# A change to a kernel

A Trainium2 kernel in Tile. Each change is traced through the code before it is run; then its result is given, and at the end why.

## The inputs

From the reference program:

~~~python
D_MODEL = 2048
BATCH = 1
SEQ = 512
DEPTH = 1
CHUNK = 64
N_MIXERS = 4
CONV_KERNEL = 31
LN_EPS = 1e-5
RWKV_HEAD_DIM = 64
RWKV_HEADS = D_MODEL // RWKV_HEAD_DIM
DECAY_LORA = 96
AAA_LORA = 96
GATE_LORA = 256
GN_EPS = 64e-5
SHORT_KERNEL = 3
FOX_HEAD_DIM = 128
FOX_HEADS = D_MODEL // FOX_HEAD_DIM
Q_BLOCK = 128
D_FF = 4 * D_MODEL
RMS_EPS = 1e-6
kernel_name = "hybrid_conformer_rwkv7_shortconv_fox_trunk"
_drawn_inputs = setup_inputs
def setup_inputs(seed: int = 0) -> dict:
    key = jax.random.key(seed)
    ks = iter(jax.random.split(key, 48))
    D = D_MODEL
    nA, nB, nC, nD = (_n_layers_of(m) for m in range(N_MIXERS))
    H, N = RWKV_HEADS, RWKV_HEAD_DIM
    def nrm(shape, scale):
        return jax.random.normal(next(ks), shape, jnp.float32) * scale
    def gain(shape):
        return 1.0 + nrm(shape, 0.02)
    inp = {}
    inp["x"] = nrm((BATCH, SEQ, D), 1.0)
    inp["norm1_g"] = gain((DEPTH, D))
    inp["norm2_g"] = gain((DEPTH, D))
    inp["mlp_w1"] = nrm((DEPTH, D, D_FF), D ** -0.5)
    inp["mlp_w2"] = nrm((DEPTH, D_FF, D), D_FF ** -0.5)
    inp["cc_w_in"] = nrm((nA, D, 2 * D), D ** -0.5)
    inp["cc_b_in"] = nrm((nA, 2 * D), 0.02)
    inp["cc_dw"] = nrm((nA, CONV_KERNEL, D), CONV_KERNEL ** -0.5)
    inp["cc_dw_b"] = nrm((nA, D), 0.02)
    inp["cc_ln_g"] = gain((nA, D))
    inp["cc_ln_b"] = nrm((nA, D), 0.02)
    inp["cc_w_out"] = nrm((nA, D, D), D ** -0.5)
    inp["cc_b_out"] = nrm((nA, D), 0.02)
    inp["rw_mu"] = jax.random.uniform(next(ks), (nB, 6, D), jnp.float32)
    inp["rw_w_rkv"] = nrm((nB, 3, D, D), D ** -0.5)
    inp["rw_w0"] = jax.random.uniform(next(ks), (nB, D), jnp.float32, -6.0, -1.0)
    inp["rw_w1"] = nrm((nB, D, DECAY_LORA), D ** -0.5)
    inp["rw_w2"] = nrm((nB, DECAY_LORA, D), 0.5 * DECAY_LORA ** -0.5)
    inp["rw_a0"] = nrm((nB, D), 0.02)
    inp["rw_a1"] = nrm((nB, D, AAA_LORA), D ** -0.5)
    inp["rw_a2"] = nrm((nB, AAA_LORA, D), AAA_LORA ** -0.5)
    inp["rw_g1"] = nrm((nB, D, GATE_LORA), D ** -0.5)
    inp["rw_g2"] = nrm((nB, GATE_LORA, D), GATE_LORA ** -0.5)
    inp["rw_k_k"] = 0.85 + nrm((nB, D), 0.1)
    inp["rw_k_a"] = 1.0 + nrm((nB, D), 0.1)
    inp["rw_r_k"] = nrm((nB, H, N), 0.1)
    inp["rw_gn_g"] = gain((nB, D))
    inp["rw_gn_b"] = nrm((nB, D), 0.02)
    inp["rw_w_o"] = nrm((nB, D, D), D ** -0.5)
    inp["sc_w_in"] = nrm((nC, D, 3 * D), D ** -0.5)
    inp["sc_conv_w"] = nrm((nC, SHORT_KERNEL, D), SHORT_KERNEL ** -0.5)
    inp["sc_w_out"] = nrm((nC, D, D), D ** -0.5)
    w_qkv = nrm((nD, D, 3 * D), D ** -0.5)
    w_f = nrm((nD, D, FOX_HEADS), 0.1 * D ** -0.5)
    inp["fx_w_qkvf"] = jnp.concatenate([w_qkv, w_f], axis=-1)
    inp["fx_b_f"] = jax.random.uniform(next(ks), (nD, FOX_HEADS), jnp.float32, 1.0, 5.0)
    inp["fx_w_o"] = nrm((nD, D, D), D ** -0.5)
    inp["final_g"] = gain((D,))
    return inp
def setup_inputs(seed=0):
    import zlib
    import numpy as np
    out = dict(_drawn_inputs(seed))
    spreads = {}
    factors = {'norm1_g': 4.382,
     'norm2_g': 3.318,
     'cc_b_in': 4.415,
     'cc_ln_g': 4.163,
     'cc_ln_b': 5.001,
     'cc_b_out': 3.082,
     'final_g': 8.082,
     'cc_dw_b': 6.826}
    for name, (base, spread) in spreads.items():
        noise = np.random.default_rng([zlib.crc32(name.encode()), seed]).standard_normal(out[name].shape)
        drawn = base * np.exp(spread * noise) if base else spread * noise
        out[name] = __import__('jax').numpy.asarray(drawn.astype(out[name].dtype))
    for name, factor in factors.items():
        out[name] = (out[name] * factor).astype(out[name].dtype)
    return out
~~~

## The kernel

This version passes the check below.

~~~python
from contextlib import ExitStack
import numpy as np
import concourse.bacc as bacc
import concourse.bass as bass
import concourse.tile as tile
from concourse import mybir
from concourse._compat import with_exitstack
from concourse.bass_utils import run_bass_kernel_spmd
from concourse.masks import make_identity
F32 = mybir.dt.float32
F32R = mybir.dt.float32r
AF = mybir.ActivationFunctionType
ALU = mybir.AluOpType
PSUM = bass.MemoryType.PSUM
P = 128
T = 512
D = 2048
FF = 8192
NT = D // P
NTOK = T // P
KC = 31
LN_EPS = 1e-5
RMS_EPS = 1e-6
GROUP = 8
NG = FF // P // GROUP
POOL_TAPS = 6
V_G1, V_G2, V_BV, V_BG, V_DWB, V_LNG, V_LNB, V_BOUT = (16 * i for i in range(8))
V_DW = 128
V_END = V_DW + KC * NT
@with_exitstack
def trunk(ctx: ExitStack, tc: tile.TileContext, xT, vec, fg, w_in, w_out, w1, w2a, w2b, out):
    nc = tc.nc
    const = ctx.enter_context(tc.tile_pool(name="const", bufs=1))
    big = ctx.enter_context(tc.tile_pool(name="big", bufs=16))
    wts = ctx.enter_context(tc.tile_pool(name="wts", bufs=4))
    tmp = ctx.enter_context(tc.tile_pool(name="tmp", bufs=2))
    psm = ctx.enter_context(tc.tile_pool(name="psm", bufs=6, space=PSUM))
    psx = ctx.enter_context(tc.tile_pool(name="psx", bufs=2, space=PSUM))
    def bank(tag="mm"):
        return (psm if tag == "mm" else psx).tile([P, 512], F32, tag=tag, name=tag)
    class Stream:
        AHEAD = 4
        def __init__(self, items):
            self.items = items
            self.made = []
        def emit(self):
            src, eng = self.items[len(self.made)]
            raw = wts.tile([P, 1024], F32, tag="raw", name="raw", bufs=4)
            nc.sync.dma_start(out=raw, in_=src)
            hi = wts.tile([P, 1024], F32R, tag="wh", name="wh")
            lo = wts.tile([P, 1024], F32R, tag="wl", name="wl")
            nc.scalar.copy(out=hi, in_=raw)
            eng.tensor_tensor(out=lo, in0=raw, in1=hi.bitcast(F32), op=ALU.subtract)
            self.made.append((hi, lo))
        def get(self, i):
            while len(self.made) < min(i + 1 + self.AHEAD, len(self.items)):
                self.emit()
            return self.made[i]
    items = []
    for j in range(NT):
        items += [(w_in[j, c], nc.gpsimd if j > 1 or c == 3 else nc.vector) for c in range(4)]
    for q in range(4):
        items += [(w_out[q, c], nc.gpsimd) for c in range(8)]
    for g in range(NG):
        items += [(w1[g * GROUP + f, c], nc.gpsimd if c else nc.vector) for f in range(GROUP) for c in range(2)]
        if g < NG - 1:
            items += [(w2a[g, n, c], nc.gpsimd if c % 2 else nc.vector) for n in range(4) for c in range(4)]
        else:
            items += [(w2a[g, n, c], nc.gpsimd if c % 2 else nc.vector) for n in range(4) for c in range(2)]
    stream = Stream(items)
    cursor = [0]
    def chunk():
        got = stream.get(cursor[0])
        cursor[0] += 1
        return got
    v = const.tile([P, V_END], F32, name="v")
    nc.scalar.dma_start(out=v[:, :V_DW], in_=vec[:, :V_DW])
    def col(base, j):
        return v[:, base + j : base + j + 1]
    ident = const.tile([P, P], F32, name="ident")
    ones = const.tile([P, P], F32, name="ones")
    nc.vector.memset(ones, 1.0)
    mean1 = const.tile([P, P], F32, name="mean1")
    nc.vector.memset(mean1, 1.0 / P)
    eps_rms = const.tile([P, 1], F32, name="eps_rms")
    nc.vector.memset(eps_rms, RMS_EPS)
    eps_ln = const.tile([P, 1], F32, name="eps_ln")
    nc.vector.memset(eps_ln, LN_EPS)
    NU = 3
    us = [const.tile([P, KC - 1 + T], F32, name=f"u{i}") for i in range(NU)]
    for u in us:
        nc.vector.memset(u[:, : KC - 1], 0.0)
    def inv_sqrt(var, eps_tile, eps, n):
        s = tmp.tile([P, n], F32, tag="st", name="s", bufs=12)
        nc.scalar.activation(out=s, in_=var, func=AF.Sqrt, bias=eps_tile, scale=1.0)
        y = tmp.tile([P, n], F32, tag="st", name="y", bufs=12)
        nc.vector.reciprocal(out=y, in_=s)
        ve = tmp.tile([P, n], F32, tag="st", name="ve", bufs=12)
        nc.vector.tensor_scalar(out=ve, in0=var, scalar1=eps, scalar2=-0.5, op0=ALU.add, op1=ALU.mult)
        yy = tmp.tile([P, n], F32, tag="st", name="yy", bufs=12)
        nc.vector.tensor_tensor(out=yy, in0=y, in1=y, op=ALU.mult)
        nc.vector.tensor_tensor(out=yy, in0=yy, in1=ve, op=ALU.mult)
        r = tmp.tile([P, n], F32, tag="st", name="r", bufs=12)
        nc.vector.scalar_tensor_tensor(out=r, in0=yy, scalar=1.5, in1=y, op0=ALU.add, op1=ALU.mult)
        return r
    def col_sums(dst, acc):
        for b in range(NTOK):
            nc.tensor.matmul(out=dst[:, b : b + 1], lhsT=acc[:, b * P : (b + 1) * P], rhs=ones[:, 0:1], start=True, stop=True)
    def spread(cols):
        diag = tmp.tile([P, NTOK, P], F32, tag="row", name="diag", bufs=2)
        nc.vector.tensor_tensor(
            out=diag,
            in0=ident.unsqueeze(1).broadcast_to([P, NTOK, P]),
            in1=cols.unsqueeze(2).broadcast_to([P, NTOK, P]),
            op=ALU.mult,
        )
        ps = bank("ax")
        nc.tensor.matmul(out=ps, lhsT=ones, rhs=diag.rearrange("p b t -> p (b t)"), start=True, stop=True)
        return ps
    def split_scaled(src, g, name):
        hi = big.tile([P, T], F32R, tag="hh", name=f"{name}h")
        lo = big.tile([P, T], F32R, tag="hl", name=f"{name}l")
        nc.scalar.activation(out=hi, in_=src, func=AF.Copy, scale=g)
        nc.vector.scalar_tensor_tensor(out=lo, in0=src, scalar=g, in1=hi.bitcast(F32), op0=ALU.mult, op1=ALU.subtract)
        return hi, lo
    def mm3(ps, w, x, first, last):
        (wh, wl), (xh, xl) = w, x
        nc.tensor.matmul(out=ps, lhsT=wh, rhs=xh, start=first, stop=False)
        nc.tensor.matmul(out=ps, lhsT=wh, rhs=xl, start=False, stop=False)
        nc.tensor.matmul(out=ps, lhsT=wl, rhs=xh, start=False, stop=last)
    acc1 = const.tile([P, T], F32, name="acc1")
    acc2 = const.tile([P, T], F32, name="acc2")
    shift = const.tile([P, T], F32, name="shift")
    xt = [big.tile([P, T], F32, tag="xa", name=f"xt{k}") for k in range(NT)]
    h = [None] * NT
    pvg = [None] * NT
    def in_chunk(j, c):
        if c == 0:
            pvg[j] = (bank(), bank())
        wh, wl = chunk()
        for i in range(4):
            k = 4 * c + i
            for o, ps in zip((0, P), pvg[j]):
                sl = slice(i * 2 * P + o, i * 2 * P + o + P)
                mm3(ps, (wh[:, sl], wl[:, sl]), h[k], k == 0, k == NT - 1)
    def gate(j, row=None):
        pv, pg = pvg[j]
        u = us[j % NU]
        if row is not None:
            tv = tmp.tile([P, T], F32, tag="t", name="tv", bufs=4)
            nc.vector.tensor_tensor(out=tv, in0=row, in1=pv, op=ALU.mult)
            tg = tmp.tile([P, T], F32, tag="t", name="tg", bufs=4)
            nc.vector.tensor_tensor(out=tg, in0=row, in1=pg, op=ALU.mult)
            pv, pg = tv, tg
        sig = tmp.tile([P, T], F32, tag="t", name="sig", bufs=4)
        nc.scalar.activation(out=sig, in_=pg, func=AF.Sigmoid, bias=col(V_BG, j))
        if j > 0:
            sums(j - 1)
        nc.vector.scalar_tensor_tensor(out=u[:, KC - 1 :], in0=pv, scalar=col(V_BV, j), in1=sig, op0=ALU.add, op1=ALU.mult)
    def conv(j, pool_taps):
        u = us[j % NU]
        dj = big.tile([P, T], F32, tag="da", name=f"d{j}")
        def tap(k):
            return u[:, k : k + T], v[:, V_DW + j * KC + k : V_DW + j * KC + k + 1]
        pacc = None
        for k in range(pool_taps):
            a, w = tap(k)
            prod = tmp.tile([P, T], F32, tag="prod", name="prod", bufs=3)
            nc.scalar.activation(out=prod, in_=a, func=AF.Copy, scale=w)
            if k == 0:
                if j == 0:
                    first = prod
                    continue
                first = shift
            if pacc is None:
                pacc = tmp.tile([P, T], F32, tag="pacc", name="pacc")
                nc.gpsimd.tensor_tensor(out=pacc, in0=prod, in1=first, op=ALU.subtract if k == 0 else ALU.add)
            else:
                nc.gpsimd.tensor_tensor(out=pacc, in0=pacc, in1=prod, op=ALU.add)
        ca = [bank("ax"), bank("ax")]
        for n, k in enumerate(range(pool_taps, KC)):
            c = ca[n % 2]
            o = c if k < KC - 1 else dj
            a, w = tap(k)
            if n == 0:
                nc.vector.tensor_scalar(out=o, in0=a, scalar1=w, scalar2=col(V_DWB, j), op0=ALU.mult, op1=ALU.add)
            elif n == 1:
                nc.vector.tensor_scalar(out=o, in0=a, scalar1=w, scalar2=None, op0=ALU.mult)
            else:
                nc.vector.scalar_tensor_tensor(out=o, in0=a, scalar=w, in1=c, op0=ALU.mult, op1=ALU.add)
            if k == KC - 4:
                nc.vector.tensor_tensor(out=c, in0=c, in1=pacc, op=ALU.add)
            yield
        d.append(dj)
        nc.vector.tensor_tensor(out=dj, in0=dj, in1=ca[1 - n % 2], op=ALU.add)
    def sums(j):
        dj = d[j]
        if j == 0:
            ps = bank("ax")
            nc.tensor.matmul(out=ps, lhsT=mean1, rhs=dj, start=True, stop=True)
            nc.scalar.copy(out=shift, in_=ps)
            nc.vector.tensor_tensor(out=dj, in0=dj, in1=shift, op=ALU.subtract)
            nc.gpsimd.tensor_copy(out=acc1, in_=dj)
            nc.scalar.activation(out=acc2, in_=dj, func=AF.Square)
        else:
            nc.gpsimd.tensor_tensor(out=acc1, in0=acc1, in1=dj, op=ALU.add)
            sq = tmp.tile([P, T], F32, tag="t", name="sq", bufs=4)
            nc.scalar.activation(out=sq, in_=dj, func=AF.Square)
            nc.gpsimd.tensor_tensor(out=acc2, in0=acc2, in1=sq, op=ALU.add)
    def run(gen):
        for _ in gen:
            pass
    d = []
    for k in range(NT):
        nc.sync.dma_start(out=xt[k], in_=xT[:, k, :])
        if k % 4 == 0:
            stream.emit()
        h[k] = split_scaled(xt[k], col(V_G1, k), "x")
        if k == 0:
            nc.scalar.activation(out=acc1, in_=xt[k], func=AF.Square)
        else:
            sq = tmp.tile([P, T], F32, tag="t", name="sq", bufs=4)
            if k % 2:
                nc.vector.tensor_tensor(out=sq, in0=xt[k], in1=xt[k], op=ALU.mult)
            else:
                nc.scalar.activation(out=sq, in_=xt[k], func=AF.Square)
            nc.gpsimd.tensor_tensor(out=acc1, in0=acc1, in1=sq, op=ALU.add)
    make_identity(nc, ident)
    nc.sync.dma_start(out=v[:, V_DW:], in_=vec[:, V_DW:])
    for c in range(4):
        in_chunk(0, c)
    in_chunk(1, 0)
    st = bank("ax")
    col_sums(st, acc1)
    ms = tmp.tile([P, NTOK], F32, tag="st", name="ms", bufs=12)
    nc.vector.tensor_scalar(out=ms, in0=st[:, :NTOK], scalar1=1.0 / D, scalar2=None, op0=ALU.mult)
    r1 = spread(inv_sqrt(ms, eps_rms, RMS_EPS, NTOK))
    row1 = tmp.tile([P, T], F32, tag="row", name="row1", bufs=2)
    nc.scalar.copy(out=row1, in_=r1)
    for c in range(1, 4):
        in_chunk(1, c)
    gate(0, row1)
    taps0 = conv(0, 2)
    for k in range(NT):
        t = tmp.tile([P, T], F32, tag="t", name="hn", bufs=4)
        (nc.gpsimd if k % 2 else nc.vector).tensor_tensor(out=t, in0=xt[k], in1=row1, op=ALU.mult)
        h[k] = split_scaled(t, col(V_G1, k), "h")
        next(taps0)
    run(taps0)
    gate(1, row1)
    run(conv(1, POOL_TAPS))
    for j in range(2, NT - 1):
        for c in range(4):
            in_chunk(j, c)
        gate(j)
        if j < NT - 2:
            run(conv(j, POOL_TAPS))
    j = NT - 1
    H = T // 2
    PE_TAPS = (9, 9)
    ACT_TAPS = (6, 6)
    diags = tmp.tile([P, max(PE_TAPS), P], F32, tag="dg", name="dg", bufs=1)
    for n in range(max(PE_TAPS)):
        k = KC - 1 - n
        nc.scalar.activation(out=diags[:, n, :], in_=ident, func=AF.Copy, scale=v[:, V_DW + j * KC + k : V_DW + j * KC + k + 1])
    u = us[j % NU]
    dl = big.tile([P, T], F32, tag="da", name="dl")
    held = None
    class Half:
        def __init__(self, s):
            self.s = s
            self.sl = slice(s * H, (s + 1) * H)
            self.nv, self.np = ACT_TAPS[s], PE_TAPS[s]
        def tap(self, k):
            o = self.s * H + k
            return u[:, o : o + H], v[:, V_DW + j * KC + k : V_DW + j * KC + k + 1]
        def project(self, c):
            if c == 0:
                self.pv, self.pg = bank(), bank()
            wh, wl = held[c]
            for i in range(4):
                k = 4 * c + i
                x = (h[k][0][:, self.sl], h[k][1][:, self.sl])
                for o, ps in ((0, self.pv), (P, self.pg)):
                    sl = slice(i * 2 * P + o, i * 2 * P + o + P)
                    mm3(ps[:, :H], (wh[:, sl], wl[:, sl]), x, k == 0, k == NT - 1)
        def gate(self):
            sig = tmp.tile([P, H], F32, tag="t", name="sig", bufs=4)
            nc.scalar.activation(out=sig, in_=self.pg[:, :H], func=AF.Sigmoid, bias=col(V_BG, j))
            nc.vector.scalar_tensor_tensor(out=u[:, KC - 1 + self.s * H : KC - 1 + (self.s + 1) * H], in0=self.pv[:, :H],
                                           scalar=col(V_BV, j), in1=sig, op0=ALU.add, op1=ALU.mult)
        def act_taps(self, lo, hi):
            for k in range(lo, hi):
                a, w = self.tap(k)
                prod = tmp.tile([P, H], F32, tag="prod", name="prod", bufs=3)
                nc.scalar.activation(out=prod, in_=a, func=AF.Copy, scale=w)
                if k == 0:
                    self.pacc = tmp.tile([P, H], F32, tag="pah", name="pah")
                    nc.gpsimd.tensor_tensor(out=self.pacc, in0=prod, in1=shift[:, self.sl], op=ALU.subtract)
                else:
                    nc.gpsimd.tensor_tensor(out=self.pacc, in0=self.pacc, in1=prod, op=ALU.add)
        def pe_taps(self, lo, hi):
            if lo == 0:
                self.pe = bank()
            for n in range(lo, hi):
                nc.tensor.matmul(out=self.pe[:, :H], lhsT=diags[:, n, :], rhs=self.tap(KC - 1 - n)[0], start=n == 0, stop=n == self.np - 1)
        def dve_taps(self):
            dj = dl[:, self.sl]
            ca = [bank("ax")[:, :H], dj]
            end = KC - self.np
            for n, k in enumerate(range(self.nv, end)):
                c = ca[n % 2]
                a, w = self.tap(k)
                o = c
                if n == 0:
                    nc.vector.tensor_scalar(out=o, in0=a, scalar1=w, scalar2=col(V_DWB, j), op0=ALU.mult, op1=ALU.add)
                elif n == 1:
                    nc.vector.tensor_scalar(out=o, in0=a, scalar1=w, scalar2=None, op0=ALU.mult)
                else:
                    nc.vector.scalar_tensor_tensor(out=o, in0=a, scalar=w, in1=c, op0=ALU.mult, op1=ALU.add)
                yield
            nc.vector.tensor_tensor(out=dj, in0=dj, in1=ca[0], op=ALU.add)
            yield
            nc.vector.tensor_tensor(out=dj, in0=dj, in1=self.pacc, op=ALU.add)
            yield
            nc.vector.tensor_tensor(out=dj, in0=dj, in1=self.pe[:, :H], op=ALU.add)
        def cols(self, base, src, first, last):
            for b in range(2):
                o = b * P + (self.s * H if src.shape[-1] == T else 0)
                nc.tensor.matmul(out=self.st[:, base + b : base + b + 1], lhsT=src[:, o : o + P], rhs=ones[:, 0:1],
                                 start=first and b == 0, stop=last and b == 1)
        def base_sums(self):
            self.st = bank()
            self.cols(0, acc1, True, False)
            self.cols(2, acc2, False, False)
        def square(self):
            self.sq = tmp.tile([P, H], F32, tag="t", name="sq", bufs=4)
            nc.scalar.activation(out=self.sq, in_=dl[:, self.sl], func=AF.Square)
        def small(self, name):
            return tmp.tile([P, 2], F32, tag="st", name=name, bufs=12)
        def moments(self):
            m2 = tmp.tile([P, 4], F32, tag="st", name="m2", bufs=12)
            nc.vector.tensor_scalar(out=m2, in0=self.st[:, :4], scalar1=1.0 / D, scalar2=None, op0=ALU.mult)
            self.m, e2 = m2[:, :2], m2[:, 2:]
            var = self.small("var")
            nc.vector.tensor_tensor(out=var, in0=self.m, in1=self.m, op=ALU.mult)
            nc.vector.tensor_tensor(out=var, in0=e2, in1=var, op=ALU.subtract)
            self.var = self.small("var")
            nc.vector.tensor_scalar(out=self.var, in0=var, scalar1=0.0, scalar2=LN_EPS, op0=ALU.max, op1=ALU.add)
            self.root = self.small("root")
            nc.scalar.activation(out=self.root, in_=self.var, func=AF.Sqrt)
        def diag(self, cols):
            dg = tmp.tile([P, 2, P], F32, tag="row", name="diag", bufs=2)
            nc.vector.tensor_tensor(out=dg, in0=ident.unsqueeze(1).broadcast_to([P, 2, P]),
                                    in1=cols.unsqueeze(2).broadcast_to([P, 2, P]), op=ALU.mult)
            return dg
        def rstd(self):
            y = self.small("y")
            nc.vector.reciprocal(out=y, in_=self.root)
            yy = self.small("yy")
            nc.vector.tensor_tensor(out=yy, in0=y, in1=y, op=ALU.mult)
            nc.vector.scalar_tensor_tensor(out=yy, in0=yy, scalar=-0.5, in1=self.var, op0=ALU.mult, op1=ALU.mult)
            r = self.small("r")
            nc.vector.scalar_tensor_tensor(out=r, in0=yy, scalar=1.5, in1=y, op0=ALU.add, op1=ALU.mult)
            return r
        def put(self, i, dg):
            if i == 0:
                self.rows = bank("ax")
            nc.tensor.matmul(out=self.rows[:, i * H : (i + 1) * H], lhsT=ones, rhs=dg.rearrange("p b t -> p (b t)"), start=True, stop=True)
    vs = []
    def norm(k, halves, lo_eng):
        if len(vs) == k:
            vs.append((big.tile([P, T], F32R, tag="hh", name="vh"), big.tile([P, T], F32R, tag="hl", name="vl")))
        hi, lo = vs[k]
        for f, op in ((0, ALU.subtract), (1, ALU.mult)):
            for x in halves:
                nc.vector.tensor_tensor(out=d[k][:, x.sl], in0=d[k][:, x.sl], in1=x.rows[:, f * H : (f + 1) * H], op=op)
        sl = slice(halves[0].sl.start, halves[-1].sl.stop)
        vj = tmp.tile([P, sl.stop - sl.start], F32, tag="t", name="vj", bufs=4)
        nc.scalar.activation(out=vj, in_=d[k][:, sl], func=AF.Silu, scale=col(V_LNG, k), bias=col(V_LNB, k))
        nc.scalar.copy(out=hi[:, sl], in_=vj)
        lo_eng.tensor_tensor(out=lo[:, sl], in0=vj, in1=hi[:, sl].bitcast(F32), op=ALU.subtract)
    def out_mm(ps, w, k, sl, first):
        wh, wl = w
        hi, lo = vs[k]
        for a, x in ((wh, hi), (wl, hi), (wh, lo)):
            for n in range(4):
                wsl = slice((k % 2) * 512 + n * P, (k % 2) * 512 + (n + 1) * P)
                nc.tensor.matmul(out=ps[n][:, sl], lhsT=a[:, wsl], rhs=x[:, sl], start=first and a is wh and x is hi, stop=k == NT - 1 and x is lo)
    full = slice(0, T)
    with tc.manual_schedule():
        stream.AHEAD = 0
        held = [chunk() for _ in range(4)]
        A, B = Half(0), Half(1)
        c14 = conv(NT - 2, POOL_TAPS)
        for c in range(4):
            A.project(c)
        for _ in range(15):
            next(c14)
        A.gate()
        A.act_taps(0, A.nv)
        run(c14)
        for c in range(4):
            B.project(c)
        sums(NT - 2)
        stream.emit()
        stream.emit()
        ta, tb = A.dve_taps(), B.dve_taps()
        for _ in range(5):
            next(ta)
        B.gate()
        B.act_taps(0, 5)
        A.pe_taps(0, 4)
        A.base_sums()
        A.pe_taps(4, A.np)
        B.pe_taps(0, 4)
        run(ta)
        d.append(dl)
        A.square()
        A.cols(0, dl, False, False)
        B.pe_taps(4, 5)
        A.cols(2, A.sq, False, True)
        B.act_taps(5, B.nv)
        for _ in range(3):
            next(tb)
        A.moments()
        dgm = A.diag(A.m)
        A.put(0, dgm)
        B.base_sums()
        dgr = A.diag(A.rstd())
        A.put(1, dgr)
        B.pe_taps(5, B.np)
        norm(0, (A,), nc.vector)
        for k in range(1, 8):
            norm(k, (A,), nc.gpsimd if k % 2 else nc.vector)
            for _ in range(3):
                next(tb, None)
            if k == 1:
                stream.emit()
            if k == 3:
                stream.emit()
        run(tb)
        wq = [chunk() for _ in range(4)]
        ps = [bank() for _ in range(4)]
        for k in range(8):
            out_mm(ps, wq[k // 2], k, A.sl, k == 0)
        B.square()
        B.cols(0, dl, False, False)
        B.cols(2, B.sq, False, True)
        B.moments()
        dgm = B.diag(B.m)
        B.put(0, dgm)
        dgr = B.diag(B.rstd())
        B.put(1, dgr)
        for k in range(8):
            norm(k, (B,), nc.gpsimd if k % 2 else nc.vector)
            out_mm(ps, wq[k // 2], k, B.sl, False)
            if k % 2:
                stream.emit()
        for k in range(8, NT):
            norm(k, (A, B), nc.vector)
    stream.AHEAD = 4
    h2 = [None] * NT
    for q in range(4):
        if q:
            ps = [bank() for _ in range(4)]
        for c in range(0 if q else 4, 8):
            w = chunk()
            for k in (2 * c, 2 * c + 1):
                out_mm(ps, w, k, full, k == 0)
        for n in range(4):
            j = 4 * q + n
            nc.vector.scalar_tensor_tensor(out=xt[j], in0=ps[n], scalar=col(V_BOUT, j), in1=xt[j], op0=ALU.add, op1=ALU.add)
            if j == 0:
                nc.scalar.activation(out=acc1, in_=xt[j], func=AF.Square)
            else:
                sq = tmp.tile([P, T], F32, tag="t", name="sq", bufs=4)
                nc.scalar.activation(out=sq, in_=xt[j], func=AF.Square)
                nc.gpsimd.tensor_tensor(out=acc1, in0=acc1, in1=sq, op=ALU.add)
    for j in range(NT):
        h2[j] = split_scaled(xt[j], col(V_G2, j), "y")
    acc = []
    row2 = None
    for g in range(NG):
        a = []
        for f in range(GROUP):
            ps = bank()
            for c in range(2):
                wh, wl = chunk()
                for i in range(8):
                    k = 8 * c + i
                    sl = slice(i * P, (i + 1) * P)
                    mm3(ps, (wh[:, sl], wl[:, sl]), h2[k], k == 0, k == NT - 1)
            if row2 is None:
                st = bank("ax")
                col_sums(st, acc1)
                ms = tmp.tile([P, NTOK], F32, tag="st", name="ms", bufs=12)
                nc.vector.tensor_scalar(out=ms, in0=st[:, :NTOK], scalar1=1.0 / D, scalar2=None, op0=ALU.mult)
                r2 = spread(inv_sqrt(ms, eps_rms, RMS_EPS, NTOK))
                row2 = shift
                nc.scalar.copy(out=row2, in_=r2)
            t = tmp.tile([P, T], F32, tag="t", name="relu", bufs=4)
            nc.vector.scalar_tensor_tensor(out=t, in0=ps, scalar=0.0, in1=row2, op0=ALU.max, op1=ALU.mult)
            if g == 0 and f == 0:
                for b in range(NTOK):
                    for n in range(4):
                        x2 = big.tile([P, 512], F32, tag="da", name=f"x2_{b}_{n}")
                        pt = bank("ax")
                        for i in range(4):
                            nc.tensor.transpose(out=pt[:, i * P : (i + 1) * P], in_=xt[4 * n + i][:, b * P : (b + 1) * P], identity=ident)
                        nc.scalar.copy(out=x2, in_=pt)
                        acc.append(x2)
            sq = tmp.tile([P, T], F32, tag="t", name="sq", bufs=4)
            nc.scalar.activation(out=sq, in_=t, func=AF.Square)
            hi = big.tile([P, T], F32R, tag="xa", name="ah")
            lo = big.tile([P, T], F32R, tag="xa", name="al")
            nc.scalar.copy(out=hi, in_=sq)
            nc.vector.tensor_tensor(out=lo, in0=sq, in1=hi.bitcast(F32), op=ALU.subtract)
            a.append((hi, lo))
        last = g == NG - 1
        nk = GROUP // 2 if last else GROUP
        if last:
            wl2 = [[None] * 4 for _ in range(4)]
            for kk in range(4):
                for n in range(4):
                    raw = wts.tile([P, 1024], F32, tag="raw", name="raw", bufs=4)
                    nc.sync.dma_start(out=raw[:, :512], in_=w2b[kk, n])
                    hi = big.tile([P, 512], F32R, tag="hh", name="w2h")
                    lo = big.tile([P, 512], F32R, tag="hl", name="w2l")
                    nc.scalar.copy(out=hi, in_=raw[:, :512])
                    (nc.gpsimd if n % 2 else nc.vector).tensor_tensor(out=lo, in0=raw[:, :512], in1=hi.bitcast(F32), op=ALU.subtract)
                    wl2[kk][n] = (hi, lo)
        for n in range(4):
            ps = [bank() for _ in range(NTOK)]
            for c in range(nk // 2):
                wh, wl = chunk()
                for i in range(2):
                    k = 2 * c + i
                    for b in range(NTOK):
                        bl = slice(b * P, (b + 1) * P)
                        sl = slice(i * 512, (i + 1) * 512)
                        mm3(ps[b], (a[k][0][:, bl], a[k][1][:, bl]), (wh[:, sl], wl[:, sl]), k == 0, k == nk - 1)
            for b in range(NTOK):
                x2 = acc[b * 4 + n]
                nc.vector.tensor_tensor(out=x2, in0=x2, in1=ps[b], op=ALU.add)
    fgt = []
    for i in range(2):
        t = wts.tile([P, 1024], F32, tag="raw", name="fgt", bufs=4)
        nc.scalar.dma_start(out=t, in_=fg[i * 1024 : (i + 1) * 1024].partition_broadcast(P))
        fgt += [t[:, :512], t[:, 512:]]
    for b in range(NTOK):
        bl = slice(b * P, (b + 1) * P)
        ss = tmp.tile([P, 4], F32, tag="st", name="ss", bufs=12)
        outs = []
        for n in range(4):
            ps = bank()
            for kk in range(4):
                ak = a[4 + kk]
                mm3(ps, (ak[0][:, bl], ak[1][:, bl]), wl2[kk][n], kk == 0, kk == 3)
            x3 = acc[b * 4 + n]
            nc.vector.tensor_tensor(out=x3, in0=x3, in1=ps, op=ALU.add)
            sq = tmp.tile([P, T], F32, tag="t", name="sq", bufs=4)
            nc.scalar.activation(out=sq, in_=x3, func=AF.Square, accum_out=ss[:, n : n + 1])
            nc.vector.tensor_tensor(out=x3, in0=x3, in1=fgt[n], op=ALU.mult)
        ms = tmp.tile([P, 1], F32, tag="st", name="ms1", bufs=12)
        nc.vector.tensor_reduce(out=ms, in_=ss, axis=mybir.AxisListType.X, op=ALU.add)
        nc.vector.tensor_scalar(out=ms, in0=ms, scalar1=1.0 / D, scalar2=None, op0=ALU.mult)
        r = inv_sqrt(ms, eps_rms, RMS_EPS, 1)
        for n in range(4):
            x3 = acc[b * 4 + n]
            if n % 2:
                nc.scalar.activation(out=x3, in_=x3, func=AF.Copy, scale=r)
            else:
                nc.vector.tensor_scalar(out=x3, in0=x3, scalar1=r, scalar2=None, op0=ALU.mult)
            nc.sync.dma_start(out=out[bl, n * 512 : (n + 1) * 512], in_=x3)
def _c(a):
    return np.ascontiguousarray(a)
def kernel(x, norm1_g, norm2_g, mlp_w1, mlp_w2, cc_w_in, cc_b_in, cc_dw, cc_dw_b, cc_ln_g, cc_ln_b,
           cc_w_out, cc_b_out, final_g, **unused):
    x, norm1_g, norm2_g, mlp_w1, mlp_w2, cc_w_in, cc_b_in, cc_dw, cc_dw_b, cc_ln_g, cc_ln_b, cc_w_out, cc_b_out, final_g = (
        np.asarray(a) for a in (x, norm1_g, norm2_g, mlp_w1, mlp_w2, cc_w_in, cc_b_in, cc_dw, cc_dw_b, cc_ln_g, cc_ln_b,
                                cc_w_out, cc_b_out, final_g))
    def cols(a):
        return a.reshape(NT, P).T
    arrays = {}
    arrays["xT"] = _c(x[0].T.reshape(NT, P, T).transpose(1, 0, 2))
    dw = cc_dw[0].T.reshape(NT, P, KC).transpose(1, 0, 2).reshape(P, NT * KC)
    arrays["vec"] = _c(np.concatenate([
        cols(norm1_g[0]), cols(norm2_g[0]), cols(cc_b_in[0, :D]), cols(cc_b_in[0, D:]), cols(cc_dw_b[0]),
        cols(cc_ln_g[0]), cols(cc_ln_b[0]), cols(cc_b_out[0]), dw], axis=1))
    arrays["fg"] = _c(final_g)
    wi = cc_w_in[0].reshape(4, 4, P, 2, NT, P)
    arrays["w_in"] = _c(wi.transpose(4, 0, 2, 1, 3, 5).reshape(NT, 4, P, 1024))
    wo = cc_w_out[0].reshape(8, 2, P, 4, 512)
    arrays["w_out"] = _c(wo.transpose(3, 0, 2, 1, 4).reshape(4, 8, P, 1024))
    a1 = mlp_w1[0].reshape(2, 8, P, FF // P, P)
    arrays["w1"] = _c(a1.transpose(3, 0, 2, 1, 4).reshape(FF // P, 2, P, 1024))
    a2 = mlp_w2[0].reshape(NG, 4, 2, P, 4, 512)
    arrays["w2a"] = _c(a2.transpose(0, 4, 1, 3, 2, 5).reshape(NG, 4, 4, P, 1024))
    arrays["w2b"] = _c(mlp_w2[0][-4 * P:].reshape(4, P, 4, 512).transpose(0, 2, 1, 3))
    nc = bacc.Bacc("TRN2", target_bir_lowering=False, num_devices=1, dynamic_dma_scratch_size=1024)
    args = [nc.dram_tensor(f"in_{n}", a.shape, mybir.dt.from_np(a.dtype), kind="ExternalInput").ap() for n, a in arrays.items()]
    out = nc.dram_tensor("out_0", (T, D), F32, kind="ExternalOutput").ap()
    with tile.TileContext(nc) as tc:
        trunk(tc, *args, out)
    r = run_bass_kernel_spmd(nc, [{f"in_{n}": a for n, a in arrays.items()}], core_ids=[0])
    return r.results[0]["out_0"].reshape(1, T, D)
~~~

## The check

Each version is built for the chip and then run in the instruction-level simulator with its race detector on. The run must end, and the outputs must be finite and agree with the reference within bounds. A version can fail by a data race, a semaphore race, a deadlock, NaN or inf, wrong values, a read of memory that it has not written, or a refusal by the build. The simulator fills memory that was never written with NaN and refuses most reads of bytes that still belong to an earlier tile. Tile gives a tile its slot at its first write; tiles of one tag take their slots in the order in which the code first writes them, while other ready work may be reordered; a deadlock over slots is found when the kernel is built.

## Change 1, to the kernel above

~~~diff
--- before.py
+++ after.py
@@ -257,8 +257,8 @@
             run(conv(j, POOL_TAPS))
     j = NT - 1
     H = T // 2
-    PE_TAPS = (9, 9)
-    ACT_TAPS = (6, 6)
+    PE_TAPS = (12, 10)
+    ACT_TAPS = (8, 10)
     diags = tmp.tile([P, max(PE_TAPS), P], F32, tag="dg", name="dg", bufs=1)
     for n in range(max(PE_TAPS)):
         k = KC - 1 - n
@@ -314,15 +314,16 @@
                 o = c
                 if n == 0:
                     nc.vector.tensor_scalar(out=o, in0=a, scalar1=w, scalar2=col(V_DWB, j), op0=ALU.mult, op1=ALU.add)
-                elif n == 1:
+                elif n == 1 and self.s:
                     nc.vector.tensor_scalar(out=o, in0=a, scalar1=w, scalar2=None, op0=ALU.mult)
                 else:
-                    nc.vector.scalar_tensor_tensor(out=o, in0=a, scalar=w, in1=c, op0=ALU.mult, op1=ALU.add)
+                    nc.vector.scalar_tensor_tensor(out=o, in0=a, scalar=w, in1=self.pacc if n == 1 else c, op0=ALU.mult, op1=ALU.add)
                 yield
             nc.vector.tensor_tensor(out=dj, in0=dj, in1=ca[0], op=ALU.add)
             yield
-            nc.vector.tensor_tensor(out=dj, in0=dj, in1=self.pacc, op=ALU.add)
-            yield
+            if self.s:
+                nc.vector.tensor_tensor(out=dj, in0=dj, in1=self.pacc, op=ALU.add)
+                yield
             nc.vector.tensor_tensor(out=dj, in0=dj, in1=self.pe[:, :H], op=ALU.add)
         def cols(self, base, src, first, last):
             for b in range(2):
@@ -349,11 +350,6 @@
             nc.vector.tensor_scalar(out=self.var, in0=var, scalar1=0.0, scalar2=LN_EPS, op0=ALU.max, op1=ALU.add)
             self.root = self.small("root")
             nc.scalar.activation(out=self.root, in_=self.var, func=AF.Sqrt)
-        def diag(self, cols):
-            dg = tmp.tile([P, 2, P], F32, tag="row", name="diag", bufs=2)
-            nc.vector.tensor_tensor(out=dg, in0=ident.unsqueeze(1).broadcast_to([P, 2, P]),
-                                    in1=cols.unsqueeze(2).broadcast_to([P, 2, P]), op=ALU.mult)
-            return dg
         def rstd(self):
             y = self.small("y")
             nc.vector.reciprocal(out=y, in_=self.root)
@@ -363,23 +359,49 @@
             r = self.small("r")
             nc.vector.scalar_tensor_tensor(out=r, in0=yy, scalar=1.5, in1=y, op0=ALU.add, op1=ALU.mult)
             return r
-        def put(self, i, dg):
+        def put(self, i, cols):
             if i == 0:
                 self.rows = bank("ax")
-            nc.tensor.matmul(out=self.rows[:, i * H : (i + 1) * H], lhsT=ones, rhs=dg.rearrange("p b t -> p (b t)"), start=True, stop=True)
+            for b in range(2):
+                o = i * H + b * P
+                nc.tensor.matmul(out=self.rows[:, o : o + P], lhsT=cols[:, b : b + 1].broadcast_to([P, P]), rhs=ident, start=True, stop=True)
+            if i == 0:
+                self.mean = tmp.tile([P, H], F32, tag="row", name="mean", bufs=2)
+                nc.scalar.copy(out=self.mean, in_=self.rows[:, :H])
     vs = []
-    def norm(k, halves, lo_eng):
-        if len(vs) == k:
-            vs.append((big.tile([P, T], F32R, tag="hh", name="vh"), big.tile([P, T], F32R, tag="hl", name="vl")))
-        hi, lo = vs[k]
-        for f, op in ((0, ALU.subtract), (1, ALU.mult)):
-            for x in halves:
-                nc.vector.tensor_tensor(out=d[k][:, x.sl], in0=d[k][:, x.sl], in1=x.rows[:, f * H : (f + 1) * H], op=op)
-        sl = slice(halves[0].sl.start, halves[-1].sl.stop)
-        vj = tmp.tile([P, sl.stop - sl.start], F32, tag="t", name="vj", bufs=4)
-        nc.scalar.activation(out=vj, in_=d[k][:, sl], func=AF.Silu, scale=col(V_LNG, k), bias=col(V_LNB, k))
-        nc.scalar.copy(out=hi[:, sl], in_=vj)
-        lo_eng.tensor_tensor(out=lo[:, sl], in0=vj, in1=hi[:, sl].bitcast(F32), op=ALU.subtract)
+    class Norm:
+        def __init__(self, k, halves, lo_eng):
+            if len(vs) == k:
+                vs.append((big.tile([P, T], F32R, tag="hh", name="vh"), big.tile([P, T], F32R, tag="hl", name="vl")))
+            self.k, self.halves, self.lo_eng = k, halves, lo_eng
+            sl = slice(halves[0].sl.start, halves[-1].sl.stop)
+            self.hi, self.lo = (x[:, sl] for x in vs[k])
+            self.d = d[k][:, sl]
+        def centre(self):
+            for x in self.halves:
+                dx = d[self.k][:, x.sl]
+                nc.vector.tensor_tensor(out=dx, in0=dx, in1=x.mean, op=ALU.subtract)
+        def scale(self):
+            for x in self.halves:
+                dx = d[self.k][:, x.sl]
+                nc.vector.tensor_tensor(out=dx, in0=dx, in1=x.rows[:, H:], op=ALU.mult)
+            self.v = tmp.tile([P, H * len(self.halves)], F32, tag="t", name="vj", bufs=4)
+            nc.scalar.activation(out=self.v, in_=self.d, func=AF.Silu, scale=col(V_LNG, self.k), bias=col(V_LNB, self.k))
+            nc.scalar.copy(out=self.hi, in_=self.v)
+        def rest(self):
+            self.lo_eng.tensor_tensor(out=self.lo, in0=self.v, in1=self.hi.bitcast(F32), op=ALU.subtract)
+    def pipeline(norms, after):
+        for i, x in enumerate(norms):
+            if i == 0:
+                x.centre()
+            if i + 1 < len(norms):
+                norms[i + 1].centre()
+            x.scale()
+            if i:
+                norms[i - 1].rest()
+                after(i - 1)
+        x.rest()
+        after(i)
     def out_mm(ps, w, k, sl, first):
         wh, wl = w
         hi, lo = vs[k]
@@ -402,43 +424,37 @@
         run(c14)
         for c in range(4):
             B.project(c)
+        ta, tb = A.dve_taps(), B.dve_taps()
+        for _ in range(4):
+            next(ta)
+        B.gate()
         sums(NT - 2)
         stream.emit()
         stream.emit()
-        ta, tb = A.dve_taps(), B.dve_taps()
-        for _ in range(5):
-            next(ta)
-        B.gate()
         B.act_taps(0, 5)
-        A.pe_taps(0, 4)
+        A.pe_taps(0, A.np)
         A.base_sums()
-        A.pe_taps(4, A.np)
-        B.pe_taps(0, 4)
+        B.pe_taps(0, 5)
         run(ta)
         d.append(dl)
         A.square()
         A.cols(0, dl, False, False)
-        B.pe_taps(4, 5)
         A.cols(2, A.sq, False, True)
         B.act_taps(5, B.nv)
         for _ in range(3):
             next(tb)
         A.moments()
-        dgm = A.diag(A.m)
-        A.put(0, dgm)
+        A.put(0, A.m)
+        B.pe_taps(5, 7)
+        A.put(1, A.rstd())
         B.base_sums()
-        dgr = A.diag(A.rstd())
-        A.put(1, dgr)
-        B.pe_taps(5, B.np)
-        norm(0, (A,), nc.vector)
-        for k in range(1, 8):
-            norm(k, (A,), nc.gpsimd if k % 2 else nc.vector)
-            for _ in range(3):
+        B.pe_taps(7, B.np)
+        def between_a(i):
+            for _ in range(2):
                 next(tb, None)
-            if k == 1:
+            if i in (2, 4):
                 stream.emit()
-            if k == 3:
-                stream.emit()
+        pipeline([Norm(k, (A,), nc.gpsimd if k > 1 else nc.vector) for k in range(8)], between_a)
         run(tb)
         wq = [chunk() for _ in range(4)]
         ps = [bank() for _ in range(4)]
@@ -448,17 +464,14 @@
         B.cols(0, dl, False, False)
         B.cols(2, B.sq, False, True)
         B.moments()
-        dgm = B.diag(B.m)
-        B.put(0, dgm)
-        dgr = B.diag(B.rstd())
-        B.put(1, dgr)
-        for k in range(8):
-            norm(k, (B,), nc.gpsimd if k % 2 else nc.vector)
-            out_mm(ps, wq[k // 2], k, B.sl, False)
-            if k % 2:
-                stream.emit()
-        for k in range(8, NT):
-            norm(k, (A, B), nc.vector)
+        B.put(0, B.m)
+        B.put(1, B.rstd())
+        def between_b(i):
+            if i < 8:
+                out_mm(ps, wq[i // 2], i, B.sl, False)
+                if i % 2:
+                    stream.emit()
+        pipeline([Norm(k, (B,) if k < 8 else (A, B), nc.gpsimd if k % 2 else nc.vector) for k in range(NT)], between_b)
     stream.AHEAD = 4
     h2 = [None] * NT
     for q in range(4):
~~~

### Trace

1. Hunks, in order.
 - `PE_TAPS = (12, 10)`, `ACT_TAPS = (8, 10)`: tap ranges; tag "dg" grows from 9 to 12 matrices.
 - `dve_taps`: half A seeds n == 1 from `self.pacc` and drops the late add; B keeps it.
 - `diag` goes. `put` takes columns, uses a broadcast stationary operand with `ident`, and copies the mean to a "row" tile.
 - `norm` becomes class `Norm` plus `pipeline`; tags "t", "hh", "hl".
 - The schedule moves `B.gate` before `sums`, regroups PE taps and moves the `stream.emit()` calls.
 - The second pass covers k 0..15 in one pipeline, odd lows on GpSimd.

2. Tap coverage. A: ACT 0..7; DVE from 8 to end = 31-12 = 19, so 8..18; PE k = 30-n for n = 0..11, so 19..30. B: ACT 0..9, DVE 10..20, PE 21..30. Each sums to 31 with no overlap. `diags` is filled for n = 0..11, and `diags[:, n]` depends only on k = 30-n, so both halves may share it.

3. Does the larger "dg" fit? Bytes per partition, 32-byte padding.
 - const: v 624*4 = 2496; ident, ones, mean1 1536; two eps 64; three u at 2168 padded to 2176 = 6528; acc1, acc2, shift 6144. Sum 16768.
 - big: four tags (hh, hl, da, xa) * 16 * 2048 = 131072.
 - wts: three tags * 4 * 4096 = 49152.
 - tmp: st 12*32 = 384; row 4096; t 8192; prod 6144; pacc 4096; dg 12*512 = 6144; pah 2048. Sum 31104.
 - Total 228096. Trainium skill's SBUF page gives 224 KiB active, 229376, less the descriptor scratch. The code sets that to 1024, leaving 228352 if counted per partition. It fits with at most 256 bytes over. "mean" is 1024 bytes inside the 2048-byte "row" slot, so nothing else grows.

4. Does A read `pacc` too early? `A.act_taps(0, A.nv)` is written before `ta` starts, so `self.pacc` exists and all eight adds precede the n == 1 read. There c is `dj`, and only `in1` becomes pacc, so `dj` is written without being read. GpSimd's chain needs ACT's prods, which need only `A.gate`; nothing in it needs DVE work after n == 1. B's n == 1 goes to `elif n == 1 and self.s`, and its pacc is added later, after all ten taps were issued.

5. Does `dl` keep its place in "da"? d0..d14 plus dl are 16 tiles in 16 slots. `run(c14)` writes d14 before the first `next(ta)` pair writes dl.

6. "ax", two banks. c14 holds both until `run(c14)`. Then ta takes one and tb the other. `A.put(0)` takes ta's bank, whose last access is in `run(ta)`, earlier on DVE. `B.put(0)` takes tb's, finished by then: tb has 11 taps plus three adds, so 14 resumptions finish it; it gets 3 + 16. `sums(14)` takes no bank because j is not 0. A.rows and B.rows both live to k = 15 with no third claimant between.

7. "mm", six banks. A.pv, A.pg, B.pv, B.pg, A.pe, A.st fill six. B.pe and B.st then need two of these banks; A.pv and A.pg are both free after `A.gate`. At the four `ps` banks, only B.pe and B.st can be live: B.pv and B.pg end at `B.gate`, A.pe at `run(ta)`, A.st at `A.moments`. Four remain, so no cycle.

8. PE order against DVE. `A.pe_taps(0, A.np)` needs A's half of u, columns up to 286, written by A.gate over 30..285. `B.pe_taps(0, 5)` needs B.gate, now after four ta steps, each of which depends on nothing later. `run(ta)` needs A.pe, issued before. B's ranges 0-5, 5-7, 7-10 have start at n = 0 and stop at n = 9, in a bank of their own, so `put` and `base_sums` between them clear nothing of it.

9. `sums(NT - 2)` after B.gate: acc1 and acc2 still receive d14 before `A.base_sums` in the code, and the cross-engine read is a tracked dependency. ACT meets B's sigmoid, then the square, then the emits' copies; those copies wait on `held` buffers last read by B.project, already ahead on PE.

10. The new matmul. `cols[:, b : b + 1].broadcast_to([P, P])` is lhsT[p, m] = cols[p]; rhs is ident. Output [m, t] = sum over p of cols[p]*ident[p, t] = cols[t], the same on every partition: the row wanted. Both operands are fp32 in SBUF; the step 0 lies in the free dimension, not the partition one. The skill's tensor-engine page limits column steps only for fast weight load, which fp32 does not use; a zero step otherwise has no stated prohibition, and it is expressible as a step/count pair. `cols` is `m2[:, :2]` or the tile r, each of width 2.

11. Does start=True in four pieces of one bank hurt? Each piece is a complete single-matmul group. The skill's PSUM page says the clear affects bits and not data, so earlier columns survive. `put(1)` writes the bank that ACT reads for `self.mean`; Tile serialises same-bank accesses of two engines within a tensor, so this is ordered.

12. `Norm`. All tiles of `vs` are made in the constructor, but slots come at the first write: hi by ACT in k order, lo in `rest` in k order across GpSimd and DVE. Each needs an h pair last read by B.project. For k >= 8 the slice is 0..512, `self.v` is 512 wide, and A and B each supply mean and `rows[:, H:]`.

13. `pipeline` by hand. i = 0: centre 0, centre 1, scale 0. i = 1: centre 2, scale 1, rest 0, after 0. i = 15: scale 15, rest 14, after 14; then rest 15, after 15. Every item is centred once, before its scale. At most two vj tiles are unfinished in "t" with four slots, and a reused slot's `rest` has already been issued.

14. Weights. Emits 64 and 65, then at i = 2 and 4 emits 66 and 67, make wq four existing chunks. In the B pass the emit at i = 1 needs wq[0], whose last reads are the out_mm calls for k = 0 and 1, issued just before; GpSimd's `rest(1)` stands before that emit's subtract, so its queue does not block itself. i = 3, 5, 7 repeat this. The later loop starts at chunk c = 4, index 68, already emitted.

15. Weighing. The riskiest new accesses are the 6144-byte "dg", closed by 228096 against 228352, and the zero-step stationary operand, closed by the lhsT algebra and its free-dimension step. No ordering, slot or value fault was found; a refusal by the build over those two is the residual risk. The forecast is that the version passes.

Verdict before the run: it passes the check (chance of passing: 87 in 100).

### Result

The version passed the check.

## Why change 1 passed

A near version read memory that it had not written, or went out of bounds:

~~~text
RuntimeError: Attempt to read data for sbuf tensor vl_3423 (id: 518) accessed memory that's potentially conflicting with
  - hl_542 (line 122, id: 130)
~~~

From that version to this one:

~~~diff
--- before.py
+++ after.py
@@ -391,5 +391,5 @@
         def rest(self):
             self.lo_eng.tensor_tensor(out=self.lo, in0=self.v, in1=self.hi.bitcast(F32), op=ALU.subtract)
-    def pipeline(norms, between):
+    def pipeline(norms, after):
         for i, x in enumerate(norms):
             if i == 0:
@@ -400,6 +400,7 @@
             if i:
                 norms[i - 1].rest()
-            between(i)
+                after(i - 1)
         x.rest()
+        after(i)
     def out_mm(ps, w, k, sl, first):
         wh, wl = w
~~~

The easiest place to break is the low half of the split. In the B pass, `out_mm(ps, wq[i // 2], i, B.sl, False)` reads `lo[:, B.sl]` of `vs[i]`, and only `rest` writes those columns. In `pipeline`, `rest` runs one trip behind `scale`. What keeps it right is that `norms[i - 1].rest()` comes just before `after(i - 1)`, and the last item gets `x.rest()` and then `after(i)`.

The near version called `between(i)` after `norms[i - 1].rest()`, so on trip i `rest` had finished only items up to i - 1. The diff changes nothing outside `pipeline`, so its callback was the printed one, and `out_mm` for i read B's half of `lo` before its writer was issued. The A pass had already written the other half, so the tile probably held its slot while those columns still belonged to an earlier `hl`. That fits the message: `vl_3423` conflicting with `hl_542`. Which item it was is not printed; item 0 is likely.

The rule comes from the message and the stated check: most reads need an earlier-issued write of the same bytes through the same tile, not one by an earlier tile. Tile orders a read only after writes that the code has already issued.

The trace in hindsight. The forecast was right. Step 13 decided it by running "rest 0, after 0" and "then rest 15, after 15", though it never said that `out_mm` reads the `lo` which `rest` writes; step 15 named other accesses as riskiest.

Step 4, "all eight adds precede the n == 1 read": eight GpSimd operations precede it, one subtract at k = 0 and seven adds. Step 8, "columns up to 286": A's highest tap, k = 30, reads columns 30 to 285.

The result settles, for the build and simulator, the doubts of steps 3 and 10: "dg" fits and the zero-step stationary operand is accepted. On a chip the zero step is not run.

To carry over. When a loop is software-pipelined so that one stage lags by a trip, check for each callback that the index it gets names an item whose last writer has already been issued, separately for each half of a tile, including the final item.
